# A change to a kernel

A Trainium2 kernel in raw Bass. Each change is traced through the code before it is run; then its result is given, and at the end why.

## The inputs

From the reference program:

~~~python
D_MODEL = 1024
BATCH = 1
SEQ = 128
DEPTH = 1
DEC_BATCH = 1
DEC_SEQ = 512
PAST_LEN = 128
F32 = jnp.float32
GRID_W = 64
D_MIX = 512
A_HEADS = 8
A_HD = 64
A_LORA_W = 64
A_LORA_A = 64
A_LORA_G = 128
B_HEADS = 8
B_HD = 64
WIN_R = 8
WIN_C = 16
C_GROUP = 16
C_GROUPS = D_MIX // C_GROUP
C_STATE = 64
N_EXPERTS = 64
TOP_K = 8
N_GROUPS = 8
TOPK_GROUPS = 4
D_EXPERT = 128
D_SHARED = 128
ROUTED_SCALE = 2.5
LN_EPS = 1e-5
GN_EPS = 64e-5
NEG = -1e30
Q_BLOCK = 128
DN_ALPHA = (2 * DEPTH) ** 0.25
DN_BETA = (8 * DEPTH) ** -0.25
A_COLS = 3 * D_MIX + 2 * A_LORA_W + 2 * A_LORA_A + A_LORA_G
IN_COLS = A_COLS + 3 * D_MIX + D_MIX + 3 * D_MODEL
kernel_name = 'hybrid_rwkv7_natten_s5_moe_diffusion_step'
~~~

The reference program's inputs, by name, type and shape:

~~~text
x_prompt: float32 [1, 128, 1024]
x_sample: float32 [1, 512, 1024]
c: float32 [1, 1024]
cache_na_k: float32 [1, 1, 8, 128, 64]
cache_na_v: float32 [1, 1, 8, 128, 64]
state_rwkv: float32 [1, 1, 2, 8, 64, 64]
state_s5_re: float32 [1, 1, 2, 32, 64]
state_s5_im: float32 [1, 1, 2, 32, 64]
c_ctx: float32 [1024]
w_ada: float32 [1, 1024, 6144]
b_ada: float32 [1, 6144]
w_in: float32 [1, 1024, 7040]
rwkv_mu: float32 [1, 1920]
rwkv_w0: float32 [1, 2, 512]
rwkv_w2: float32 [1, 2, 64, 512]
rwkv_a0: float32 [1, 2, 512]
rwkv_a2: float32 [1, 2, 64, 512]
rwkv_g2: float32 [1, 128, 512]
rwkv_kk: float32 [1, 512]
rwkv_ka: float32 [1, 512]
rwkv_rk: float32 [1, 512]
rwkv_gn_g: float32 [1, 512]
rwkv_gn_b: float32 [1, 512]
na_rpb: float32 [1, 8, 15, 31]
s5_a_re: float32 [1, 2, 32, 64]
s5_a_im: float32 [1, 2, 32, 64]
s5_log_dt: float32 [1, 2, 32]
s5_b_re: float32 [1, 32, 64, 16]
s5_b_im: float32 [1, 32, 64, 16]
s5_c_re: float32 [1, 32, 16, 64]
s5_c_im: float32 [1, 32, 16, 64]
s5_d: float32 [1, 512]
s5_w_glu: float32 [1, 512, 512]
s5_b_glu: float32 [1, 512]
w_branch: float32 [1, 3, 512, 1024]
w_out: float32 [1, 1024, 1024]
ln1_g: float32 [1, 1024]
ln1_b: float32 [1, 1024]
router_w: float32 [1, 1024, 64]
router_bias: float32 [1, 64]
exp_w_gate: float32 [1, 64, 1024, 128]
exp_w_up: float32 [1, 64, 1024, 128]
exp_w_down: float32 [1, 64, 128, 1024]
sh_w_gate: float32 [1, 1024, 128]
sh_w_up: float32 [1, 1024, 128]
sh_w_down: float32 [1, 128, 1024]
ln2_g: float32 [1, 1024]
ln2_b: float32 [1, 1024]
~~~

## The kernel

This version passes the check below. Parts that the changes do not touch are left out, as marked.

~~~python
import itertools
from contextlib import ExitStack
import concourse.bass as bass
from concourse import mybir
from concourse.alu_op_type import AluOpType as ALU
F32 = mybir.dt.float32
F32R = mybir.dt.float32r
I32 = mybir.dt.int32
U32 = mybir.dt.uint32
ACT = mybir.ActivationFunctionType
AX = mybir.AxisListType
ds = bass.ds
P = 128
D = 1024
KT = D // P
TS, TP = 512, 128
N = TS + TP
NT = N // P
MIX = 512
MT = MIX // P
HEADS, HD = 8, 64
ACOLS = 3 * MIX + 2 * 64 + 2 * 64 + 128
RT = ACOLS // P
QCOL, KCOL, VCOL, UCOL, GCOL = ACOLS, ACOLS + MIX, ACOLS + 2 * MIX, ACOLS + 3 * MIX, ACOLS + 4 * MIX
# ... lines 25 to 30 left out
E_N, E_F, TOPK = 64, 128, 8
# ... lines 32 to 58 left out
def ts512(j):
    return ds(j * 512, 512)
# ... lines 61 to 63 left out
G_N, G_CH, G_ST = 32, 16, 64
# ... lines 65 to 69 left out
ROUND = 12582912.0
# ... lines 71 to 74 left out
ZCOLS = ([t * P for t in ZA] + [KCOL + q * P for q in range(MT)] + [QCOL + q * P for q in range(MT)]
# ... lines 76 to 92 left out
def s5_cmul(eng, link, out_re, out_im, xr, xi, yr, yi, t, negate_im=False):
# ... lines 94 to 106 left out
def front_phase(nc, m, a):
    with ExitStack() as ctx:
        def sb(name, shape, dt=F32):
            return ctx.enter_context(nc.sbuf_tensor(name, shape, dt))
        def pb(name, shape):
            return ctx.enter_context(nc.psum_tensor(name, shape, F32))
# ... lines 113 to 128 left out
        def s5b(name, shape):
            return s5c.enter_context(nc.sbuf_tensor(name, shape, F32))
# ... lines 131 to 211 left out
        with nc.Block() as block:
            @block.sync
            def _(sp):
                def tile_in(i):
                    if i < NZ:
                        col = ZCOLS[i]
                    else:
                        col = VCOL + (i % 4) * P
# ... lines 220 to 377 left out
            def _(pe):
                mm, turn = nc.tensor.matmul, nc.tensor.transpose
# ... lines 380 to 396 left out
                def ada_late(tau):
                    for j in LATE_TAU.get(tau, ()):
# ... lines 399 to 403 left out
                        for b in range(2):
                            for c in range(2):
                                col = 2 * (16 + j - 1 + b) + c
# ... lines 407 to 418 left out
                def local(i, d, j4):
# ... lines 420 to 422 left out
                    for j in range(4):
                        jj = 4 * j4 + j
                        for c in range(2):
                            for e in range(2):
                                pr = slice(e * G_ST, (e + 1) * G_ST)
# ... lines 428 to 440 left out
                def lora_mm(n):
                    kind, f, d = lora(n)
                    wt, tile = (w2, LW_T) if kind == 0 else (a2, LA_T)
                    pr = slice(d * HD, (d + 1) * HD)
# ... lines 445 to 549 left out
            def _(act):
# ... lines 551 to 601 left out
                def rooted(f):
                    act.wait_ge(m.r_n_mm, f + 1)
                    if f >= 2:
                        act.wait_ge(m.r_kkn, f - 1)
                    A(rn[:, f % 2, 0:TS], px[0][:], ACT.Sqrt)
                    A(rn[:, f % 2, TS:N], px[1][:, 0:TP], ACT.Sqrt).then_inc(m.r_rt, 1)
# ... lines 608 to 875 left out
def s5_scan(nc, m, a):
    NSL = 2 * NC
    with ExitStack() as ctx:
        def sb(name, shape):
            return ctx.enter_context(nc.sbuf_tensor(name, shape, F32))
# ... lines 881 to 890 left out
        def pb(name, shape):
            return ctx.enter_context(nc.psum_tensor(name, shape, F32))
# ... lines 893 to 907 left out
        with nc.Block() as block:
# ... lines 909 to 967 left out
            def _(act):
# ... lines 969 to 976 left out
                for n in range(16):
                    c, d, j4 = n // 8, n // 4 % 2, n % 4
                    act.wait_ge(m.s_zz_mm, n + 1)
                    nc.scalar.activation(zz[:, c, 4 * j4:4 * j4 + 4, d * NC:(d + 1) * NC], ps_z[:, n % 4, :, 0:NC],
                                         ACT.Identity).then_inc(m.s_zz_sb, 1)
# ... lines 982 to 1020 left out
        with nc.Block() as block:
# ... lines 1022 to 1034 left out
            def _(pe):
                nc.tensor.transpose(ps_g[0:G_ST, 0, 0:P], fin[:].rearrange("p c d j -> p (c d j)"), m.ident[:]).then_inc(m.s_fin_mm, 1)
                pe.wait_ge(m.s_lt, 80)
                def outputs(j4):
# ... lines 1039 to 1045 left out
                    for j in range(4):
                        for d in range(2):
                            for c in range(2):
                                for e in range(2):
                                    pr = slice(e * G_ST, (e + 1) * G_ST)
# ... lines 1051 to 1106 left out
            def _(act):
                def evict(j4):
                    act.wait_ge(m.s_y5_mm, 2 * j4 + 2)
                    nc.scalar.activation(by_token(j4, 1), y_out(j4, 1), ACT.Identity).then_inc(m.s_wt_sb, 1)
# ... lines 1111 to 1134 left out
def rwkv_phase(nc, m, a):
    with ExitStack() as ctx:
        def sb(name, shape):
            return ctx.enter_context(nc.sbuf_tensor(name, shape, F32))
# ... lines 1139 to 1201 left out
def attention_lane(nc, m, a, ctx):
# ... lines 1203 to 1205 left out
    def sb(name, shape):
        return ctx.enter_context(nc.sbuf_tensor(name, shape, F32))
# ... lines 1208 to 1286 left out
    def pe_lane(pe):
# ... lines 1288 to 1297 left out
        for h in range(HEADS):
# ... lines 1299 to 1301 left out
            for i in range(NT):
# ... lines 1303 to 1317 left out
                nc.tensor.transpose(ps_y[:, 0:P], p_sb[:, TS:TS + P], m.ident[:]).then_inc(m.n_tr, 1)
# ... lines 1319 to 1339 left out
        V = nc.vector
# ... lines 1341 to 1382 left out
    def act_lane(act):
        A = nc.scalar.activation
        for o in range(HSLOTS):
            yield
        def out(h, i):
# ... lines 1388 to 1390 left out
            A(y_tok[:, i, h * HD:(h + 1) * HD], ps_y[:, P:P + HD], ACT.Identity, scale=rinv[:]).then_inc(m.n_o, 1)
        for h in range(HEADS):
            for i in range(NT):
# ... lines 1394 to 1401 left out
                if i < QT:
# ... lines 1403 to 1405 left out
                    A(pT[:, 0:TS], ps_x[:], ACT.Identity).then_inc(m.n_pA, 1)
# ... lines 1407 to 1410 left out
def rwkv_units(nc, m, a):
# ... lines 1412 to 1414 left out
    with ExitStack() as ctx:
        def sb(name, shape):
            return ctx.enter_context(nc.sbuf_tensor(name, shape, F32))
# ... lines 1418 to 1434 left out
        bank = [banks[:, i] for i in range(4)]
# ... lines 1436 to 1457 left out
        with nc.Block() as block:
# ... lines 1459 to 1480 left out
            def _(pe):
                mm = nc.tensor.matmul
# ... lines 1483 to 1608 left out
            def _(dve):
                V = nc.vector
                fill = Lane(t_dve(dve), iter(()))
                def scans(n):
# ... lines 1613 to 1619 left out
                    V.tensor_tensor(dm[:], cs[:], cs[:, :, P // 2 - 1:P // 2].to_broadcast([P, MT, P]), ALU.subtract).then_inc(m.c_cs, 1)
                    dve.wait_ge(m.c_cs, n * 2 + 2)
                    V.tensor_tensor(dp[:], dm[:], sig[:], ALU.subtract).then_inc(m.c_d, 1)
                def sums(n):
                    dve.wait_ge(m.c_y, n * 2 + 2)
                    V.tensor_reduce(mv[:, 0], ys[:], AX.X, ALU.add).then_inc(m.c_sum, 1)
                    dve.wait_ge(m.c_sum, n + 1)
                    V.tensor_scalar(mv[:, 1], mv[:, 0], 1.0 / HD, None, ALU.mult).then_inc(m.c_mu, 1)
                def squares(n):
                    dve.wait_ge(m.c_sq, n + 1)
                    V.tensor_reduce(mv[:, 2], yq[:], AX.X, ALU.add).then_inc(m.c_sqs, 1)
# ... lines 1631 to 1707 left out
            def _(act):
# ... lines 1709 to 1730 left out
                for n in range(UNITS):
                    act.wait_ge(m.c_gr, n * 10 + 2)
                    for b in half:
                        A(lo[b], banks[b, 0:2, :, b], ACT.Identity).then_inc(m.c_L, 1)
                    rows, cols = coupling(n % 2)
                    A(lc[rows], banks[rows, 0:2, :, cols], ACT.Identity).then_inc(m.c_L, 1)
# ... lines 1737 to 1740 left out
                    for b, out in ((2, ktok), (3, btok)):
                        act.wait_ge(m.c_kb_mm, n * 2 + b - 1)
                        A(out[:], bank[b][:].rearrange("p q c -> p (q c)"), ACT.Identity).then_inc(m.c_kb, 1)
                    fill(FILL_TURNED[1])
                    for j in range(LJ):
                        for g in range(2):
# ... lines 1747 to 1749 left out
                            A(gg[b, g], bank[g][b, :, 0:HD], ACT.Identity).then_inc(m.c_gsb, 1)
                        if j == LJ - 1:
                            for e in range(2):
                                act.wait_ge(m.c_rh_mm, n * 2 + 2)
                                A(rhs[:, e], bank[2 + e][:, :, 0:HD], ACT.Identity).then_inc(m.c_rh, 1)
# ... lines 1755 to 1763 left out
                    A(un[:], u_ps, ACT.Identity, scale=-1.0).then_inc(m.c_un, 1)
# ... lines 1765 to 1767 left out
                    for e in range(2):
                        act.wait_ge(m.c_y_mm, n * 2 + e + 1)
                        A(ys[:, e:HEADS:2, :], bank[2 + e][:, :, 0:HD], ACT.Identity).then_inc(m.c_y, 1)
# ... lines 1771 to 1774 left out
            def _(pool):
# ... lines 1776 to 1790 left out
                def centre(n):
                    pool.wait_ge(m.c_mu, n + 1)
                    G.tensor_tensor(ys[:], ys[:], mv[:, 1].unsqueeze(2).to_broadcast([P, HEADS, HD]), ALU.subtract).then_inc(m.c_yc, 1)
                def scaled(n):
# ... lines 1795 to 1797 left out
                    G.tensor_tensor(ys[:], ys[:], mv[:, 3].unsqueeze(2).to_broadcast([P, HEADS, HD]), ALU.mult).then_inc(m.c_nrm, 1)
# ... lines 1799 to 1835 left out
def rwkv_finish(nc, m, a):
    with ExitStack() as ctx:
        def sb(name, shape):
            return ctx.enter_context(nc.sbuf_tensor(name, shape, F32))
# ... lines 1840 to 1846 left out
        ps_t = ctx.enter_context(nc.psum_tensor("ps_ft", [P, 2, 512], F32))
# ... lines 1848 to 1850 left out
        with nc.Block() as block:
            @block.sync
            def _(sp):
                sp.dma_start(g2[:], a["rwkv_g2"]).then_inc(m.f_w, 16)
                sp.dma_start(gg_[:], a["rwkv_gn_g"].partition_broadcast(P)).then_inc(m.f_gn, 16)
                sp.dma_start(gb[:], a["rwkv_gn_b"].partition_broadcast(P)).then_inc(m.f_gn, 16)
# ... lines 1857 to 1881 left out
            def _(pool):
                for t in range(NT):
                    if t >= 2:
                        pool.wait_ge(m.f_y, t - 1)
                    nc.gpsimd.tensor_tensor(bv[:, t % 2], m.vt[:, t].rearrange("p (h v) -> p h v", h=HEADS),
                                            m.bon[:, t].unsqueeze(2).to_broadcast([P, HEADS, HD]), ALU.mult).then_inc(m.f_bv, 1)
# ... lines 1888 to 1901 left out
            def _(act):
                for d in range(2):
                    act.wait_ge(m.f_s_mm, d + 1)
                    nc.scalar.activation(so[:, d].rearrange("v h k -> v (h k)"), ps_s[0:HD, d, :], ACT.Identity).then_inc(m.f_s, 1)
                for t in range(NT):
                    act.wait_ge(m.f_t_mm, t + 1)
                    nc.scalar.activation(ya[:, :, t * P:(t + 1) * P], ps_t[:, t % 2, :].rearrange("p (q c) -> p q c", q=MT),
                                         ACT.Identity).then_inc(m.f_t, 1)
# ... lines 1910 to 1913 left out
def merge_phase(nc, m, a):
    FT = D // P
    NH = N // 2
    ORDER = [(n, f) for n in (1, 2, 0) for f in range(FT)]
    LAST = len(ORDER)
    mT = m.mT
    with ExitStack() as c2:
        def sb2(name, shape, dt=F32):
# ... lines 1922 to 1928 stand in the diff
        gs = h2_flat[:, 4 * MIX:4 * MIX + 4 * N].rearrange("p (r n) -> p r n", r=4)
        pb_0, pb_1 = (c2.enter_context(nc.psum_tensor(x, [P, 2, 512], F32)) for x in ("ps_b0", "ps_b1"))
        (m.g_y0, m.g_y1, m.g_y2, m.g_w0, m.g_w1, m.g_w2, m.g_w3, m.g_s0, m.g_s1, m.g_s2, m.g_s3, m.g_yhi, m.g_ylo, m.g_whi,
         m.g_wlo, m.g_b_mm, m.g_pr, m.g_sum, m.o_w, m.o_x, m.o_g) = sems(
            nc, m, "g_y0 g_y1 g_y2 g_w0 g_w1 g_w2 g_w3 g_s0 g_s1 g_s2 g_s3 g_yhi g_ylo g_whi g_wlo g_b_mm g_pr g_sum "
            "o_w o_x o_g")
# ... lines 1935 to 1938 left out
        with nc.Block() as block:
            @block.sync
            def _(sp):
                for t, (n, f) in enumerate(ORDER):
# ... lines 1943 to 1953 left out
                    if t % 3 == 2:
                        sp.dma_start(m.wo[:, t // 3], w_out[:, t // 3]).then_inc(m.o_w, 16)
# ... lines 1956 to 1978 left out
            def _(act):
                A = nc.scalar.activation
                def rounded(t):
# ... lines 1982 to 1984 left out
                    A(w_hi[:, t % 2], w[:, t % 4], ACT.Identity).then_inc(m.g_whi, 1)
                def branch(b):
                    act.wait_ge(y_land[b], 16)
                    if b == 2:
                        act.wait_ge(m.g_b_mm, FT)
                    A(y_hi[:, b % 2], y_in[:, b % 2], ACT.Identity).then_inc(m.g_yhi, 1)
# ... lines 1991 to 1998 stand in the diff
                    if t + 1 < LAST:
                        rounded(t + 1)
                    if t % FT == FT - 3 and t // FT < 2:
                        branch(t // FT + 1)
                act.dma_start(m.x1[:, 0:NT - 1], a["x_sample"].rearrange("(t p) d -> p t d", p=P)).then_inc(m.o_x, 16)
                act.dma_start(m.x1[:, NT - 1], a["x_prompt"]).then_inc(m.o_x, 16)
            @block.vector
            def _(dve):
# ... lines 2007 to 2011 left out
                for t, (n, f) in enumerate(ORDER):
# ... lines 2013 to 2020 left out
                    if t >= FT:
                        dve.wait_ge(m.g_pr, t + 1)
                        V.tensor_tensor(mT[:, f], mT[:, f], pr[:, b], ALU.add).then_inc(m.g_sum, 1)
# ... lines 2024 to 2033 left out
JOBS = (N * TOPK + E_N * (SLOTS - 1)) // SLOTS + 1
JG = 4
GROUPS = (JOBS + JG - 1) // JG
JCOLS = JG * GROUPS + JG
def residual_router_phase(nc, m, a):
    FT = D // P
    GE = E_N // EGROUPS
    mT = m.mT
    SELECT = ((0, 2), (2, 4), (4, 5))
# ... lines 2043 to 2050 stand in the diff
        m8 = sb("ro_m8", [P, NT, EGROUPS, 8])
        top, gates, slot = m.top, m.gates, m.slot
        grp, rank = sb("ro_grp", [P, NT, EGROUPS]), sb("ro_rank", [P, NT, EGROUPS])
        gt, eq = sb("ro_gt", [P, NT, EGROUPS, EGROUPS]), sb("ro_eq", [P, NT, EGROUPS, EGROUPS])
        low = sb("ro_low", [P, EGROUPS, EGROUPS])
        sm = sb("ro_sum", [P, NT])
        before, ones = sb("ro_before", [P, P]), sb("ro_ones", [P, P])
        col_i, tok_i = sb("ro_coli", [P, P], I32), sb("ro_toki", [P, NT * TOPK + 1], I32)
        col, tok = sb("ro_col", [P, P]), sb("ro_tok", [P, NT * TOPK + 1])
        cnt, nb, end, start = (sb(x, [P, E_N]) for x in ("ro_cnt", "ro_nb", "ro_end", "ro_start"))
        pl, job, place = (sb(x, [P, NT, TOPK]) for x in ("ro_pl", "ro_job", "ro_place"))
        hot_p = wo[:].rearrange("p k c -> p (k c)")[:, 0:NT * TOPK * P].rearrange("p (q c) -> p q c", q=NT * TOPK)
        hot_j = mT[:].rearrange("p k n -> p (k n)")[:, 0:NT * TOPK * JCOLS].rearrange("p (q c) -> p q c", q=NT * TOPK)
        je = sb("ro_je", [P, 2])
        wg, wu, wd = sb("sh_wg", [P, KT, E_F]), sb("sh_wu", [P, KT, E_F]), sb("sh_wd", [P, D])
        sg, hu, hh = sb("sh_sg", [P, N]), sb("sh_hu", [P, N]), sb("sh_hh", [P, N])
        ps_o = ctx.enter_context(nc.psum_tensor("ps_mo", [P, 2, D], F32))
# ... lines 2068 to 2085 stand in the diff
                sp.dma_start(wu[:], a["sh_w_up"].rearrange("(k p) f -> p k f", p=P)).then_inc(m.u_w, 16)
                sp.dma_start(wd[:], a["sh_w_down"]).then_inc(m.u_wd, 16)
                for t in range(NT):
                    sp.wait_ge(m.o_h2, t + 1)
                    sp.dma_start(m.h2_dram[t * P:(t + 1) * P, :], h2[:, t % 2]).then_inc(m.o_hw[t % 2], 16)
                sp.wait_ge(m.o_hw[0], 16 * ((NT + 1) // 2))
                sp.wait_ge(m.o_hw[1], 16 * (NT // 2))
            @block.gpsimd
            def _(pool):
# ... lines 2095 to 2099 left out
                G.iota(tok_i[:, 0:NT * TOPK].rearrange("p (t j) -> p t j", t=NT), pattern=[[TOPK * P, NT], [1, TOPK]], base=1,
                       channel_multiplier=TOPK)
                G.iota(tok_i[:, NT * TOPK:], pattern=[[0, 1]], base=0, channel_multiplier=1).then_inc(m.t_iota, 1)
                pool.wait_ge(m.t_iota, 1)
                G.affine_select(out=low[:], in_=low[:], compare_op=ALU.is_ge, fill=0.0, base=-1,
                                pattern=[[1, EGROUPS], [-1, EGROUPS]], channel_multiplier=0)
                G.affine_select(out=before[:], in_=before[:], compare_op=ALU.is_ge, fill=0.0, base=-1,
# ... lines 2107 to 2112 stand in the diff
                    G.tensor_tensor(x, x, lng[:], ALU.mult).then_inc(m.o_pl, 1)
                    pool.wait_ge(m.o_pl, t + 1)
                    G.tensor_tensor(x, x, lnb[:], ALU.add).then_inc(m.o_ln, 1)
                for c, sl in enumerate(halves):
# ... lines 2117 to 2122 stand in the diff
                def project(t):
                    if t >= 2:
                        pe.wait_ge(m.o_tp, t - 1)
                    for h in range(2):
                        for k in range(FT):
                            last = mm(ps_o[:, t % 2, ts512(h)], mT[:, k, t * P:(t + 1) * P], wo[:, k, ts512(h)],
                                      start=(k == 0), stop=(k == FT - 1))
                    last.then_inc(m.o_mm, 1)
                def turn(t):
                    pe.wait_ge(m.o_h2, t + 1)
                    for h in range(2):
                        if t:
                            pe.wait_ge(m.o_ht, 2 * t + h - 1)
                        for k in range(4):
                            last = nc.tensor.transpose(ps_t[:, h, k * P:(k + 1) * P],
                                                       h2[:, t % 2, (4 * h + k) * P:(4 * h + k + 1) * P], m.ident[:])
                        last.then_inc(m.o_t_mm, 1)
                def logits(t):
# ... lines 2141 to 2157 stand in the diff
                    if t:
                        turn(t - 1)
# ... lines 2160 to 2169 stand in the diff
                        mm(ps_c[:, t, :], ones[:], chosen[:, u, :], start=(u == 0), stop=False)
                    mm(ps_c[:, t, :], before[:], chosen[:, t, :], start=(t == 0), stop=True)
# ... lines 2172 to 2193 stand in the diff
                def rooted(t):
                    act.wait_ge(m.o_sqv, t + 1)
                    A(mv[:, t, 3:4], mv[:, t, 2:3], ACT.Sqrt).then_inc(m.o_sq, 1)
                def turned(t):
                    for h in range(2):
                        act.wait_ge(m.o_t_mm, 2 * t + h + 1)
                        A(m.h2T[:, 4 * h:4 * h + 4, t * P:(t + 1) * P], ps_t[:, h].rearrange("p (k c) -> p k c", k=4),
                          ACT.Identity).then_inc(m.o_ht, 1)
                def scored(t0, t1):
# ... lines 2203 to 2211 stand in the diff
                turned(NT - 1)
                scored(4, 5)
                for c, sl in enumerate(halves):
# ... lines 2215 to 2229 stand in the diff
                    dve.wait_ge(m.o_mm, t + 1)
                    V.tensor_tensor(tp[:, t % 2], ps_o[:, t % 2], g1[:, c], ALU.mult).then_inc(m.o_tp, 1)
                    dve.wait_ge(m.o_tp, t + 1)
                    link(V.scalar_tensor_tensor(x, x, ALPHA, tp[:, t % 2], ALU.mult, ALU.add))
                    norm_stats(V, dve, link, m, x, st[:, t], mv[:, t], m.o_sqv, m.o_sq, t)
                    V.tensor_scalar(x, x, mv[:, t, 0:1], mv[:, t, 3:4], ALU.subtract, ALU.mult).then_inc(m.o_nrm, 1)
                def modulate(t):
                    c = t // (NT - 1)
                    dve.wait_ge(m.o_ln, t + 1)
                    if t >= 2:
                        dve.wait_ge(m.o_t_mm, 2 * t - 2)
                        dve.wait_ge(m.o_hw[t % 2], 16 * (t // 2))
                    link(V.tensor_tensor(h2[:, t % 2], m.x1[:, t], s2[:, c], ALU.mult))
                    V.tensor_tensor(h2[:, t % 2], h2[:, t % 2], b2[:, c], ALU.add).then_inc(m.o_h2, 1)
                def select(i):
                    t0, t1 = SELECT[i]
                    n, T = t1 - t0, slice(t0, t1)
                    dve.wait_ge(m.t_sc, i + 1)
                    if i == 0:
                        dve.wait_ge(m.t_b, 16)
                        dve.wait_ge(m.t_const, 1)
                    link(V.tensor_tensor(sel[:, T], sc[:, T], rb[:].unsqueeze(1).to_broadcast([P, n, E_N]), ALU.add))
                    for t in range(t0, t1):
                        for g in range(EGROUPS):
                            last = V.max(m8[:, t, g], sel[:, t, g * GE:(g + 1) * GE])
                    link(last)
                    link(V.tensor_tensor(grp[:, T], m8[:, T, :, 0], m8[:, T, :, 1], ALU.add))
                    for t in range(t0, t1):
                        gj = grp[:, t].unsqueeze(1).to_broadcast([P, EGROUPS, EGROUPS])
                        gi = grp[:, t].unsqueeze(2).to_broadcast([P, EGROUPS, EGROUPS])
                        V.tensor_tensor(gt[:, t], gj, gi, ALU.is_gt)
                        last = V.tensor_tensor(eq[:, t], gj, gi, ALU.is_equal)
                    link(last)
                    link(V.tensor_tensor(eq[:, T], eq[:, T], low[:].unsqueeze(1).to_broadcast([P, n, EGROUPS, EGROUPS]), ALU.mult))
                    link(V.tensor_tensor(gt[:, T], gt[:, T], eq[:, T], ALU.add))
                    link(V.tensor_reduce(rank[:, T], gt[:, T], AX.X, ALU.add))
                    link(V.tensor_scalar(rank[:, T], rank[:, T], TOPG - 0.5, None, ALU.is_lt))
                    rk = rank[:, T].unsqueeze(3).to_broadcast([P, n, EGROUPS, GE])
                    s4 = sel[:, T].rearrange("p t (g e) -> p t g e", g=EGROUPS)
                    link(V.tensor_tensor(s4, s4, rk, ALU.mult))
                    link(V.tensor_scalar(rank[:, T], rank[:, T], -1.0, -NEG, ALU.add, ALU.mult))
                    link(V.tensor_tensor(s4, s4, rk, ALU.add))
                    for t in range(t0, t1):
                        last = V.max(top[:, t], sel[:, t])
                    link(last)
                    for t in range(t0, t1):
# ... lines 2276 to 2290 stand in the diff
                link(V.tensor_reduce(sm[:], gates[:], AX.X, ALU.add))
                link(V.reciprocal(sm[:], sm[:]))
                link(V.tensor_scalar(sm[:], sm[:], ROUTED_SCALE, None, ALU.mult))
                V.tensor_tensor(gates[:], gates[:], sm[:].unsqueeze(2).to_broadcast([P, NT, E_N]), ALU.mult)
                dve.wait_ge(m.t_cnt, 1)
                link(V.tensor_scalar(cnt[:], ps_c[:, NT, :], SLOTS / 2 - 0.5, 1.0 / SLOTS, ALU.add, ALU.mult))
                link(V.tensor_scalar(nb[:], cnt[:], ROUND, None, ALU.add))
                link(V.tensor_scalar(nb[:], nb[:], -ROUND, None, ALU.add))
# ... lines 2299 to 2304 stand in the diff
                    last = V.max(top[:, t], slot[:, t])
                link(last)
                link(V.tensor_scalar(pl[:], top[:], -SLOTS / 2 - 0.5, 1.0 / SLOTS, ALU.add, ALU.mult))
                link(V.tensor_scalar(job[:], pl[:], ROUND, None, ALU.add))
                link(V.tensor_scalar(job[:], job[:], -ROUND, None, ALU.add))
                link(V.scalar_tensor_tensor(place[:], job[:], -float(SLOTS), top[:], ALU.mult, ALU.add))
                link(V.tensor_scalar(place[:], place[:], -1.0, None, ALU.add))
                dve.wait_ge(m.o_mm, NT)
                for t in range(NT):
# ... lines 2314 to 2336 stand in the diff
            return ctx.enter_context(nc.sbuf_tensor(name, shape, dt))
# ... lines 2338 to 2344 stand in the diff
        scr = sb("me_scr", [P, 3])
        pick = sb("me_pick", [P, NT, TOPK, E_N])
        ps_x = ctx.enter_context(nc.psum_tensor("ps_jx", [P, 2, D], F32))
        ps_g, ps_u = (ctx.enter_context(nc.psum_tensor(x, [P, 512], F32)) for x in ("ps_jg", "ps_ju"))
        ps_d = ctx.enter_context(nc.psum_tensor("ps_jd", [P, D], F32))
        w_land, d_land, x_land = (sems(nc, m, " ".join(f"{x}{s}" for s in range(JG))) for x in ("j_w", "j_d", "j_x"))
# ... lines 2351 to 2355 left out
        def run(eng, group, more=0):
            end = eng.value_load(m.last_group[0:1, 0:1], min_val=0, max_val=GROUPS - 1)
# ... lines 2358 to 2363 left out
        with nc.Block() as block:
            @block.sync
            def _(sp):
                def group(i):
                    for s in range(JG):
                        n = i * JG + s
                        e = sp.value_load(m.jobs[0:1, ds(n, 1)], min_val=0, max_val=E_N - 1)
                        wait(sp, m.j_up, n - (JG - 1))
                        sp.dma_start(wg[:, s], gate_w[ds(e, 1)].rearrange("e p k f -> p (e k) f")).then_inc(w_land[s], 16)
                        sp.dma_start(wu[:, s], up_w[ds(e, 1)].rearrange("e p k f -> p (e k) f")).then_inc(w_land[s], 16)
                        wait(sp, m.j_dn, n - (JG - 1))
                        sp.dma_start(wd[:, s], a["exp_w_down"][ds(e, 1)].rearrange("e f d -> f (e d)")).then_inc(d_land[s], 16)
                run(sp, group)
            @block.gpsimd
            def _(pool):
# ... lines 2379 to 2381 left out
                def gather(s, n):
                    wait(pool, m.j_turn, n - (JG - 1))
# ... lines 2384 to 2387 left out
                    G.indirect_dma_start(xg[:, s], None, m.h2_dram, bass.IndirectOffsetOnAxis(ids[:, s:s + 1], axis=0),
                                         bounds_check=N - 1, oob_is_err=False).then_inc(x_land[s], 16)
                def scatter(i, s):
                    n, b = i * JG + s, s % 2
# ... lines 2392 to 2396 left out
                    absorb(1)
                    G.indirect_dma_start(m.yj_dram, bass.IndirectOffsetOnAxis(outs[:, b:b + 1], axis=0), yb[:, b], None,
                                         bounds_check=N * TOPK - 1, oob_is_err=False).then_inc(y_out[b], 16)
                def group(i):
                    for s in range(JG):
# ... lines 2402 to 2408 stand in the diff
                for s in range(JG):
                    pool.wait_ge(x_land[s], end * 16 + 32)
                for b in range(2):
                    pool.wait_ge(y_out[b], end * 32 + 32)
            @block.tensor
            def _(pe):
                mm = nc.tensor.matmul
                def turn(i, s, n):
                    pe.wait_ge(x_land[s], i * 16 + 16)
                    wait(pe, m.j_xt, n - 1)
                    for k in range(KT):
                        last = nc.tensor.transpose(ps_x[:, s % 2, k * P:(k + 1) * P], xg[:, s, k:D:KT], m.ident[:])
# ... lines 2421 to 2429 left out
                def down(i, s, n):
                    pe.wait_ge(d_land[s], i * 16 + 16)
                    pe.wait_ge(m.j_hh, n + 1)
                    wait(pe, m.j_y, n)
                    for h in range(2):
                        last = mm(ps_d[:, ts512(h)], hh[:], wd[:, s, ts512(h)], start=True, stop=True)
                    last.then_inc(m.j_dn, 1)
# ... lines 2437 to 2446 left out
                end = run(pe, group)
                down(end, JG - 1, end * JG + (JG - 1))
            @block.scalar
            def _(act):
                def turned(s, n):
                    act.wait_ge(m.j_turn, n + 1)
                    wait(act, m.j_up, n - 1)
                    nc.scalar.activation(xT[:, s], ps_x[:, s].rearrange("p (k c) -> p k c", k=KT), ACT.Identity).then_inc(m.j_xt, 1)
# ... lines 2455 to 2464 left out
                for c in range(2):
                    act.dma_start(m.g2[:, c], m.mods_dram[c, GATE2 * D:(GATE2 + 1) * D].partition_broadcast(P)).then_inc(m.j_vec, 16)
                act.dma_start(m.ln2g[:], a["ln2_g"].partition_broadcast(P)).then_inc(m.j_vec, 16)
                act.dma_start(m.ln2b[:], a["ln2_b"].partition_broadcast(P)).then_inc(m.j_vec, 16)
# ... lines 2469 to 2471 left out
            def _(dve):
                V = nc.vector
                def mul(n):
                    dve.wait_ge(m.j_sg, n + 1)
                    wait(dve, m.j_dn, n)
                    V.tensor_tensor(hh[:], sg[:], ps_u[:, 0:P], ALU.mult).then_inc(m.j_hh, 1)
# ... lines 2478 to 2498 left out
                end = run(dve, group)
                rows(end, JG - 1)
def combine_phase(nc, m, a):
    with ExitStack() as ctx:
        def sb(name, shape, dt=F32):
            return ctx.enter_context(nc.sbuf_tensor(name, shape, dt))
# ... lines 2505 to 2507 left out
        g2, lng, lnb = m.g2, m.ln2g, m.ln2b
# ... lines 2509 to 2516 left out
        with nc.Block() as block:
            @block.sync
            def _(sp):
                y_tok = m.yj_dram.rearrange("(t p j) d -> t p j d", p=P, j=TOPK)
                for q in range(2 * NT):
                    if q >= NR:
                        t, h = (q - NR) // 2, q % 2
                        sp.wait_ge(m.e_mm, 2 * t + h + 1)
                        if h:
                            sp.wait_ge(m.e_used, (t + 1) * (TOPK - BYPE))
                    sp.dma_start(rows[:, q % NR], y_tok[q // 2, :, (q % 2) * HALF:(q % 2 + 1) * HALF, :]).then_inc(m.e_land[q % NR], 16)
            @block.gpsimd
            def _(pool):
                def weights(t):
                    if t >= 2:
                        pool.wait_ge(m.e_mm, 2 * (t - 1))
                    nc.gpsimd.tensor_tensor(diag[:, t % 2], m.ident[:].unsqueeze(1).to_broadcast([P, BYPE, P]),
                                            m.gj[:, t, 0:BYPE].unsqueeze(2).to_broadcast([P, BYPE, P]), ALU.mult).then_inc(m.e_dg, 1)
                for t in range(2):
                    weights(t)
                for t in range(NT):
                    x = m.acc[:, t]
                    pool.wait_ge(m.e_nrm, t + 1)
                    nc.gpsimd.tensor_tensor(x, x, lng[:], ALU.mult).then_inc(m.e_pl, 1)
                    pool.wait_ge(m.e_pl, t + 1)
                    nc.gpsimd.tensor_tensor(x, x, lnb[:], ALU.add).then_inc(m.e_ln, 1)
                    pool.wait_ge(m.e_ln, t + 1)
                    o = a["y_prompt"] if t == NT - 1 else a["y_sample"][t * P:(t + 1) * P, :]
                    pool.dma_start(o, m.acc[:, t]).then_inc(m.e_out, 16)
# ... lines 2546 to 2569 left out
            def _(dve):
                V = nc.vector
                link = Chain(dve, m.e_dve)
                for t in range(NT):
# ... lines 2574 to 2580 left out
                    dve.wait_ge(m.e_used, (t + 1) * (TOPK - BYPE))
# ... lines 2582 to 2589 left out
def build(nc, a):
# ... lines 2591 to 2605 left out
    with ExitStack() as ctx:
        m.phase_sems = []
        def sb(stack, name, shape):
            return stack.enter_context(nc.sbuf_tensor(name, shape, F32))
        m.ident = sb(ctx, "ident", [P, P])
# ... lines 2611 to 2629 left out
        with ExitStack() as tail:
            m.x1 = sb(tail, "x1", [P, NT, D])
            m.mT = sb(tail, "mT", [P, D // P, N])
            m.h2T = sb(tail, "h2T", [P, KT, N])
            m.acc = sb(tail, "acc", [P, NT, D])
            m.gj = sb(tail, "gj", [P, NT, TOPK])
            m.slot, m.gates = sb(tail, "ro_slot", [P, NT, E_N]), sb(tail, "ro_gates", [P, NT, E_N])
# ... lines 2637 to 2646 stand in the diff
                residual_router_phase(nc, m, a)
            clear_sems(nc, m)
            m.g2 = sb(tail, "cb_g2", [P, 2, D])
            m.ln2g, m.ln2b = sb(tail, "cb_lng", [P, D]), sb(tail, "cb_lnb", [P, D])
            moe_phase(nc, m, a)
            clear_sems(nc, m)
            combine_phase(nc, m, a)
_INS = {
    "x_prompt": (TP, D), "x_sample": (TS, D), "c": (1, D), "cache_na_k": (HEADS, 128, HD),
    "cache_na_v": (HEADS, 128, HD), "state_rwkv": (2, HEADS, HD, HD), "state_s5_re": (2, 32, 64),
    "state_s5_im": (2, 32, 64), "c_ctx": (D,), "w_ada": (D, 6 * D), "b_ada": (6 * D,), "w_in": (D, GCOL + 3 * D),
# ... lines 2658 to 2685 left out
~~~

## The check

Each version is built for the chip and then run in the instruction-level simulator with its race detector on. The run must end, and the outputs must be finite and agree with the reference within bounds. A version can fail by a data race, a semaphore race, a deadlock, NaN or inf, wrong values, a read of memory that it has not written, or a refusal by the build. The simulator fills memory that was never written with NaN and refuses most reads of bytes that still belong to an earlier tile.

## Change 1, to the kernel above

~~~diff
--- before.py
+++ after.py
@@ -1922,7 +1922,7 @@
             return c2.enter_context(nc.sbuf_tensor(name, shape, dt))
         y_hi, y_lo = sb2("mg_yh", [P, 2, MT, N], F32R), sb2("mg_yl", [P, 2, MT, N], F32R)
         w_hi, w_lo = sb2("mg_wh", [P, 2, MT, P], F32R), sb2("mg_wl", [P, 2, MT, P], F32R)
-        pr = sb2("mg_pr", [P, 2, N])
+        pr = m.xg[:].rearrange("p s d -> p (s d)")[:, 0:2 * N].rearrange("p (b n) -> p b n", b=2)
         y_in = m.acc[:].rearrange("p t d -> p (t d)")[:, 0:2 * MT * N].rearrange("p (b k n) -> p b k n", b=2, k=MT)
         h2_flat = m.h2T[:].rearrange("p k n -> p (k n)")
         w = h2_flat[:, 0:4 * MIX].rearrange("p (r k c) -> p r k c", r=4, k=MT)
@@ -1991,8 +1991,6 @@
                 for row, which in ((m.g1, GATE1), (m.s2, SCALE2), (m.b2, SHIFT2)):
                     for c in range(2):
                         act.dma_start(row[:, c], m.mods_dram[c, which * D:(which + 1) * D].partition_broadcast(P)).then_inc(m.o_g, 16)
-                act.dma_start(m.lng[:], a["ln1_g"].partition_broadcast(P)).then_inc(m.o_g, 16)
-                act.dma_start(m.lnb[:], a["ln1_b"].partition_broadcast(P)).then_inc(m.o_g, 16)
                 rounded(0)
                 branch(0)
                 for t in range(LAST):
@@ -2043,8 +2041,9 @@
     with ExitStack() as ctx:
         def sb(name, shape, dt=F32):
             return ctx.enter_context(nc.sbuf_tensor(name, shape, dt))
-        wo, g1, s2, b2, lng, lnb = m.wo, m.g1, m.s2, m.b2, m.lng, m.lnb
-        h2, tp = sb("mg_h2", [P, 2, D]), sb("mg_tp", [P, 2, D])
+        wo, g1, s2, b2 = m.wo, m.g1, m.s2, m.b2
+        lng, lnb = sb("mg_lng", [P, D]), sb("mg_lnb", [P, D])
+        h2, tp = m.xg[:, 0:2], m.xg[:, 2:4]
         st, mv = sb("mg_st", [P, NT, 2, 6]), sb("mg_mv", [P, NT, 4])
         rw, rb = sb("ro_w", [P, KT, E_N]), sb("ro_b", [P, E_N])
         sc, sel, rep, chosen = (sb(x, [P, NT, E_N]) for x in ("ro_sc", "ro_sel", "ro_rep", "ro_ch"))
@@ -2068,18 +2067,20 @@
         ps_t = ctx.enter_context(nc.psum_tensor("ps_mtr", [P, 2, 512], F32))
         ps = ctx.enter_context(nc.psum_tensor("ps_ro", [P, NT, E_N], F32))
         ps_c = ctx.enter_context(nc.psum_tensor("ps_rc", [P, NT + 1, E_N], F32))
-        ps_j = ps_t[:, 0, :]
+        ps_j, ps_je = ps_t[:, 0, :], ps_t[:, 1, :]
         pg = {(0, 0): ps_o[:, 1, 0:TS], (1, 0): ps_o[:, 1, TS:2 * TS], (0, 1): ps_o[:, 0, 0:TP], (1, 1): ps_o[:, 0, TS:TS + TP]}
         halves = (slice(0, TS), slice(TS, N))
-        (m.o_h2, m.o_hw0, m.o_hw1, m.o_mm, m.o_dve, m.o_sq, m.o_nrm, m.o_ln, m.o_t_mm, m.o_ht, m.o_tp, m.o_pl, m.o_sqv,
+        (m.o_h2, m.o_hw0, m.o_hw1, m.o_mm, m.o_dve, m.o_sq, m.o_nrm, m.o_ln, m.o_t_mm, m.o_ht, m.o_tp, m.o_pl, m.o_sqv, m.o_lv,
          m.t_w, m.t_b, m.t_mm, m.t_sc, m.t_iota, m.t_const, m.t_dve, m.t_ch, m.t_cnt, m.t_hot, m.t_tid, m.t_je, m.t_row,
          m.u_w, m.u_wd, m.u_up, m.u_sg, m.u_hu, m.u_hh, m.u_dn, m.u_acc) = sems(
-            nc, m, "o_h2 o_hw0 o_hw1 o_mm o_dve o_sq o_nrm o_ln o_t_mm o_ht o_tp o_pl o_sqv t_w t_b t_mm t_sc t_iota t_const "
+            nc, m, "o_h2 o_hw0 o_hw1 o_mm o_dve o_sq o_nrm o_ln o_t_mm o_ht o_tp o_pl o_sqv o_lv t_w t_b t_mm t_sc t_iota t_const "
             "t_dve t_ch t_cnt t_hot t_tid t_je t_row u_w u_wd u_up u_sg u_hu u_hh u_dn u_acc")
         m.o_hw = [m.o_hw0, m.o_hw1]
         with nc.Block() as block:
             @block.sync
             def _(sp):
+                sp.dma_start(lng[:], a["ln1_g"].partition_broadcast(P)).then_inc(m.o_lv, 16)
+                sp.dma_start(lnb[:], a["ln1_b"].partition_broadcast(P)).then_inc(m.o_lv, 16)
                 sp.dma_start(rw[:], a["router_w"].rearrange("(k p) e -> p k e", p=P)).then_inc(m.t_w, 16)
                 sp.dma_start(rb[:], a["router_bias"].partition_broadcast(P)).then_inc(m.t_b, 16)
                 sp.dma_start(wg[:], a["sh_w_gate"].rearrange("(k p) f -> p k f", p=P)).then_inc(m.u_w, 16)
@@ -2107,6 +2108,7 @@
                                 pattern=[[1, P]], channel_multiplier=-1)
                 G.tensor_copy(col[:], col_i[:])
                 G.tensor_copy(tok[:], tok_i[:]).then_inc(m.t_const, 1)
+                pool.wait_ge(m.o_lv, 32)
                 for t in range(NT):
                     x = m.x1[:, t]
                     pool.wait_ge(m.o_nrm, t + 1)
@@ -2117,6 +2119,10 @@
                     pool.wait_ge(m.u_sg, c + 1)
                     pool.wait_ge(m.u_hu, c + 1)
                     G.tensor_tensor(hh[:, sl], sg[:, sl], hu[:, sl], ALU.mult).then_inc(m.u_hh, 1)
+                pool.wait_ge(m.o_t_mm, 2 * NT)
+                pool.wait_ge(m.o_hw[0], 16 * ((NT + 1) // 2))
+                pool.wait_ge(m.o_hw[1], 16 * (NT // 2))
+                G.memset(m.xg[:], 0.0)
             @block.tensor
             def _(pe):
                 mm = nc.tensor.matmul
@@ -2141,17 +2147,22 @@
                     if t == 0:
                         pe.wait_ge(m.t_w, 16)
                     pe.wait_ge(m.o_ht, 2 * t + 2)
+                    if t in (2, 4):
+                        pe.wait_ge(m.t_sc, t // 2)
                     for k in range(KT):
                         last = mm(ps[:, t, :], m.h2T[:, k, t * P:(t + 1) * P], rw[:, k, :], start=(k == 0), stop=(k == KT - 1))
                     last.then_inc(m.t_mm, 1)
-                def shared_up(c):
-                    if c == 0:
+                def shared_up(c, n):
+                    if c == 0 and n == 0:
                         pe.wait_ge(m.u_w, 32)
-                    pe.wait_ge(m.o_tp, NT - 1 + c)
-                    for n, w in ((0, wg), (1, wu)):
-                        for k in range(KT):
-                            last = mm(pg[n, c], w[:, k, :], m.h2T[:, k, halves[c]], start=(k == 0), stop=(k == KT - 1))
-                    last.then_inc(m.u_up, 1)
+                        pe.wait_ge(m.o_tp, NT - 1)
+                        pe.wait_ge(m.o_ht, 2 * NT - 2)
+                    if c == 1 and n == 0:
+                        pe.wait_ge(m.o_tp, NT)
+                    for k in range(KT):
+                        last = mm(pg[n, c], (wg, wu)[n][:, k, :], m.h2T[:, k, halves[c]], start=(k == 0), stop=(k == KT - 1))
+                    if n == 1:
+                        last.then_inc(m.u_up, 1)
                 pe.wait_ge(m.o_w, 16 * FT)
                 for t in range(NT):
                     project(t)
@@ -2160,10 +2171,10 @@
                     if t >= 2:
                         logits(t - 2)
                 logits(NT - 2)
-                shared_up(0)
+                shared_up(0, 0)
                 turn(NT - 1)
                 logits(NT - 1)
-                shared_up(1)
+                shared_up(0, 1)
                 pe.wait_ge(m.t_ch, len(SELECT))
                 for t in range(NT):
                     for u in range(t):
@@ -2172,22 +2183,36 @@
                 for u in range(NT):
                     last = mm(ps_c[:, NT, :], ones[:], chosen[:, u, :], start=(u == 0), stop=(u == NT - 1))
                 last.then_inc(m.t_cnt, 1)
-                pe.wait_ge(m.u_wd, 16)
-                pe.wait_ge(m.u_hh, 2)
-                for t in range(NT):
+                for n in range(2):
+                    shared_up(1, n)
+                pe.wait_ge(m.t_je, 1)
+                nc.tensor.transpose(ps_je[0:2, 0:P], je[:], m.ident[:]).then_inc(m.t_row, 1)
+                def down(t):
+                    if t == 0:
+                        pe.wait_ge(m.u_wd, 16)
+                        pe.wait_ge(m.u_hh, 1)
+                    if t == NT - 1:
+                        pe.wait_ge(m.u_hh, 2)
                     for h in range(2):
                         n = 2 * t + h
-                        if n >= 2:
-                            pe.wait_ge(m.u_acc, n - 1)
-                        mm(ps_o[:, 1, ts512(h)], hh[:, t * P:(t + 1) * P], wd[:, ts512(h)], start=True, stop=True).then_inc(m.u_dn, 1)
-                for t in range(NT):
+                        if n >= 4:
+                            pe.wait_ge(m.u_acc, n - 3)
+                        elif n == 2:
+                            pe.wait_ge(m.u_hu, 2)
+                        mm(ps_o[:, (t + 1) % 2, ts512(h)], hh[:, t * P:(t + 1) * P], wd[:, ts512(h)],
+                           start=True, stop=True).then_inc(m.u_dn, 1)
+                def placed(t):
                     pe.wait_ge(m.t_hot, t + 1)
                     for j in range(TOPK):
                         q = t * TOPK + j
                         last = mm(ps_j[:, 0:JCOLS], hot_p[:, q, :], hot_j[:, q, :], start=(q == 0), stop=(q == NT * TOPK - 1))
-                last.then_inc(m.t_tid, 1)
-                pe.wait_ge(m.t_je, 1)
-                nc.tensor.transpose(ps_j[0:2, P:2 * P], je[:], m.ident[:]).then_inc(m.t_row, 1)
+                    if t == NT - 1:
+                        last.then_inc(m.t_tid, 1)
+                down(0)
+                for t in range(1, NT):
+                    down(t)
+                    placed(t - 1)
+                placed(NT - 1)
             @block.scalar
             def _(act):
                 A = nc.scalar.activation
@@ -2203,9 +2228,9 @@
                     act.wait_ge(m.t_mm, t1)
                     A(sc[:, t0:t1], ps[:, t0:t1], ACT.Sigmoid).then_inc(m.t_sc, 1)
                 for t in range(NT):
-                    rooted(t)
                     if t:
                         turned(t - 1)
+                    rooted(t)
                     if t == 3:
                         scored(0, 2)
                 scored(2, 4)
@@ -2215,15 +2240,16 @@
                     act.wait_ge(m.u_up, c + 1)
                     A(sg[:, sl], pg[0, c], ACT.Silu).then_inc(m.u_sg, 1)
                     A(hu[:, sl], pg[1, c], ACT.Identity).then_inc(m.u_hu, 1)
-                for n in range(2 * NT):
-                    act.wait_ge(m.u_dn, n + 1)
-                    A(m.acc[:, n // 2, ts512(n % 2)], ps_o[:, 1, ts512(n % 2)], ACT.Identity).then_inc(m.u_acc, 1)
+                for t in range(NT):
+                    for n in (2 * t, 2 * t + 1):
+                        act.wait_ge(m.u_dn, n + 1)
+                        A(m.acc[:, n // 2, ts512(n % 2)], ps_o[:, (n // 2 + 1) % 2, ts512(n % 2)], ACT.Identity).then_inc(m.u_acc, 1)
             @block.vector
             def _(dve):
                 V = nc.vector
                 link = Chain(dve, m.o_dve)
                 dve.wait_ge(m.o_x, 32)
-                dve.wait_ge(m.o_g, 128)
+                dve.wait_ge(m.o_g, 96)
                 link(V.tensor_scalar_add(s2[:], s2[:], 1.0))
                 def residual(t):
                     x, c = m.x1[:, t], t // (NT - 1)
@@ -2276,15 +2302,14 @@
                         last = V.match_replace(rep[:, t], top[:, t], sel[:, t], 3.0 * NEG)
                     link(last)
                     V.tensor_scalar(chosen[:, T], rep[:, T], 2.0 * NEG, None, ALU.is_lt).then_inc(m.t_ch, 1)
-                for t in range(NT - 1):
-                    residual(t)
+                for t in range(NT):
                     if t:
                         modulate(t - 1)
-                select(0)
-                residual(NT - 1)
-                modulate(NT - 2)
+                    if t == NT - 1:
+                        select(0)
+                    residual(t)
+                select(1)
                 modulate(NT - 1)
-                select(1)
                 select(2)
                 dve.wait_ge(m.t_ch, len(SELECT))
                 link(V.tensor_tensor(gates[:], chosen[:], sc[:], ALU.mult))
@@ -2299,6 +2324,14 @@
                 link(V.tensor_tensor_scan(end[:], ones[:, 0:E_N], nb[:], 0.0, ALU.mult, ALU.add))
                 link(V.tensor_tensor(start[:], end[:], nb[:], ALU.subtract))
                 link(V.tensor_scalar(start[:], start[:], float(SLOTS), 1.0, ALU.mult, ALU.add))
+                link(V.tensor_scalar(cnt[:], end[:], tok[:, NT * TOPK:], None, ALU.is_le))
+                link(V.tensor_reduce(je[:, 0:1], cnt[:], AX.X, ALU.add))
+                link(V.tensor_scalar(je[:, 0:1], je[:, 0:1], E_N - 1.0, None, ALU.min))
+                link(V.tensor_scalar(je[:, 1:2], end[:, E_N - 1:E_N], -0.5 - JG / 2, 1.0 / JG, ALU.add, ALU.mult))
+                link(V.tensor_scalar(je[:, 1:2], je[:, 1:2], ROUND, None, ALU.add))
+                V.tensor_scalar(je[:, 1:2], je[:, 1:2], -ROUND, None, ALU.add).then_inc(m.t_je, 1)
+                dve.wait_ge(m.t_je, 1)
+                V.tensor_copy(m.last_group[:], je[0:1, 1:2])
                 link(V.tensor_tensor(slot[:], ps_c[:, 0:NT, :], start[:].unsqueeze(1).to_broadcast([P, NT, E_N]), ALU.add))
                 link(V.tensor_tensor(slot[:], slot[:], chosen[:], ALU.mult))
                 for t in range(NT):
@@ -2314,23 +2347,15 @@
                     Q = slice(t * TOPK, (t + 1) * TOPK)
                     V.tensor_tensor(hot_p[:, Q, :], col[:].unsqueeze(1).to_broadcast([P, TOPK, P]),
                                     place[:, t, :].unsqueeze(2).to_broadcast([P, TOPK, P]), ALU.is_equal)
-                    link(V.tensor_tensor(hot_j[:, Q, :], col[:, 0:JCOLS].unsqueeze(1).to_broadcast([P, TOPK, JCOLS]),
-                                         job[:, t, :].unsqueeze(2).to_broadcast([P, TOPK, JCOLS]), ALU.is_equal))
-                    V.tensor_tensor(hot_j[:, Q, :], hot_j[:, Q, :], tok[:, Q].unsqueeze(2).to_broadcast([P, TOPK, JCOLS]),
-                                    ALU.mult).then_inc(m.t_hot, 1)
-                link(V.tensor_scalar(cnt[:], end[:], tok[:, NT * TOPK:], None, ALU.is_le))
-                link(V.tensor_reduce(je[:, 0:1], cnt[:], AX.X, ALU.add))
-                link(V.tensor_scalar(je[:, 0:1], je[:, 0:1], E_N - 1.0, None, ALU.min))
-                link(V.tensor_scalar(je[:, 1:2], end[:, E_N - 1:E_N], -0.5 - JG / 2, 1.0 / JG, ALU.add, ALU.mult))
-                link(V.tensor_scalar(je[:, 1:2], je[:, 1:2], ROUND, None, ALU.add))
-                V.tensor_scalar(je[:, 1:2], je[:, 1:2], -ROUND, None, ALU.add).then_inc(m.t_je, 1)
-                dve.wait_ge(m.t_je, 1)
-                V.tensor_copy(m.last_group[:], je[0:1, 1:2])
+                    for j in range(TOPK):
+                        q = t * TOPK + j
+                        last = V.tensor_scalar(hot_j[:, q, :], col[:, 0:JCOLS], job[:, t, j:j + 1], tok[:, q:q + 1], ALU.is_equal, ALU.mult)
+                    last.then_inc(m.t_hot, 1)
+                dve.wait_ge(m.t_row, 1)
+                V.tensor_copy(m.jobs[:], ps_je[0:1, 0:P])
                 dve.wait_ge(m.t_tid, 1)
-                dve.wait_ge(m.t_row, 1)
                 link(V.tensor_scalar(m.row[:], ps_j[:, 0:JCOLS], -1.0, None, ALU.add))
                 V.tensor_single_scalar(m.tid[:], m.row[:], 3, ALU.arith_shift_right)
-                V.tensor_copy(m.jobs[:], ps_j[0:1, P:2 * P])
 def moe_phase(nc, m, a):
     with ExitStack() as ctx:
         def sb(name, shape, dt=F32):
@@ -2338,7 +2363,7 @@
         wg, wu = sb("me_wg", [P, JG, KT, E_F]), sb("me_wu", [P, JG, KT, E_F])
         wd = sb("me_wd", [P, JG, D])
         ids, outs = sb("me_ids", [P, JG], I32), sb("me_outs", [P, 2], I32)
-        xg = sb("me_xg", [P, JG, D])
+        xg = m.xg
         xT = sb("me_xT", [P, 2, KT, P])
         sg, hh = sb("me_sg", [P, P]), sb("me_hh", [P, P])
         yb = sb("me_yb", [P, 2, D])
@@ -2402,7 +2427,6 @@
                         gather(s, i * JG + s)
                         if not (isinstance(i, int) and i == 0):
                             scatter(i - 1, s)
-                G.memset(xg[:], 0.0)
                 G.memset(scr[:], 0.0).then_inc(m.j_scr, 1)
                 pool.wait_ge(m.j_scr, 1)
                 end = run(pool, group, 1)
@@ -2637,10 +2661,10 @@
             m.top = sb(tail, "ro_top", [P, NT, 8])
             m.row, m.tid = (tail.enter_context(nc.sbuf_tensor(x, [P, JCOLS], I32)) for x in ("row", "tid"))
             m.jobs, m.last_group = (tail.enter_context(nc.sbuf_tensor(x, [1, w], I32)) for x, w in (("jobs", P), ("last_group", 1)))
+            m.xg = sb(tail, "me_xg", [P, JG, D])
             with ExitStack() as out:
                 m.wo = sb(out, "mg_wo", [P, D // P, D])
                 m.g1, m.s2, m.b2 = (sb(out, x, [P, 2, D]) for x in ("mg_g1", "mg_s2", "mg_b2"))
-                m.lng, m.lnb = sb(out, "mg_lng", [P, D]), sb(out, "mg_lnb", [P, D])
                 clear_sems(nc, m)
                 merge_phase(nc, m, a)
                 nc.all_engine_barrier()
~~~

### Trace

1. The hunks in order.
 - merge: `pr` moves onto `m.xg[:, 0:2*N]`; the `lng`/`lnb` loads leave the scalar queue, so `o_g` ends at 96.
 - router: `lng`, `lnb` become phase-local, and `h2`, `tp` become halves of `m.xg`.
 - `ps_je` is `ps_t` bank 1; `o_lv` is new; sync loads lng/lnb.
 - Pool waits `o_lv` 32, then at its end three waits and a memset of `m.xg`.
 - PE: `logits` waits on `t_sc`; `shared_up(c, n)` is split; the `je` transpose moves early; `down` alternates `ps_o` halves and interleaves with `placed`.
 - ACT: `turned` precedes `rooted`; the eviction source alternates.
 - DVE: `o_g` 96; the loop is reordered; `je` comes early; `hot_j` is built by `tensor_scalar`; `jobs` reads `ps_je`.
 - moe: `xg = m.xg` and the memset is dropped. build: `m.xg` goes into `tail`.

2. `pr` on `m.xg`. The size is 2·640 = 1280 floats against 4·1024 = 4096, so it fits. `m.xg` is F32, like the old `pr`. `nc.all_engine_barrier()` follows merge, so `h2` and `tp` writes in the router come after the last `pr` read. Slices `m.xg[:, 0:2]` and `[:, 2:4]` have shape [P, 2, D], as before.

3. Space. `m.xg` adds 16 KiB to `tail`. Merge loses `pr` (5 KiB) and lng/lnb (8 KiB): net +3 KiB. The router loses `h2`, `tp` (16 KiB) and keeps lng/lnb: net 0. moe loses its own xg: net 0. Combine carries +16 KiB, but its own buffers stand in left-out lines. In merge the printed buffers are y_hi/y_lo 2·2·4·640·4 = 40 KiB, w_hi/w_lo 8 KiB, x1 20, mT 20, h2T 20, acc 20, slot/gates 2.5, wo 32, g1/s2/b2 24, xg 16: 202.5 KiB. Other entries are gj 160 B, top 160 B, and row/tid, where JOBS = (5120+64·(SLOTS-1))//SLOTS+1. With SLOTS = 128, JOBS is 104, GROUPS 26 and JCOLS 108, giving 864 B; jobs takes 512 B and last_group a few bytes. ident is 512 B. That is 207,360 + 160 + 160 + 864 + 512 + 4 + 512 = 209,572 bytes, plus padding and unseen persistent buffers in lines 2611–2629. The Trainium skill's SBUF page gives about 208 KiB, 212,992 bytes, usable. About 3.3 KiB remains. Bonus and value tiles (`m.vt`, `m.bon`) belong to an earlier stack as far as is printed. Before the change merge stood near 201.7 KiB.

4. Router space: x1, mT, h2T, acc 80; slot/gates 2.5; xg 16; wo 32; g1/s2/b2 24; lng/lnb 8; rw 2; wg/wu/wd 12; sg/hu/hh 7.5; four [5,64] tiles 5; gt/eq 2.5; before/ones/col/col_i 2; remaining small tiles roughly 4. The sum is about 198 KiB, and the net change is zero.

5. DVE loop. Trips: residual(0); modulate(0), residual(1); modulate(1), residual(2); modulate(2), residual(3); modulate(3), select(0), residual(4); select(1); modulate(4); select(2). Modulate(2) waits `o_t_mm` 2, turn(0), and `o_hw[0]` 16. Turn(0) follows project(1) on PE. Project(1) needs nothing of tp; project(2) waits `o_tp` 1.
 PE's middle trip is project(t), turn(t-1), logits(t-2). Modulate(3) waits `o_t_mm` 4, turn(1), which follows project(2), and project(2) needs `o_tp` 1: done. Turn(1) waits `o_ht` 1 and 2 from turned(0). ACT order is rooted(0), turned(0), rooted(1), turned(1), rooted(2). turned(0) needs turn(0), which needs `o_h2` 1 from modulate(0). That runs before residual(1), whose root comes after. No cycle.

6. Does select(0) close a cycle? It waits `t_sc` 1. ACT: turned(2), rooted(3), scored(0,2), then turned(3), rooted(4). scored(0,2) waits `t_mm` 2, logits(1), in PE trip 3: project(3), turn(2), logits(1). Turn(2) needs modulate(2), before residual(3). rooted(3) needs residual(3), before select(0). Closed. PE trip 4: project(4) waits `o_tp` 3, turn(3) needs modulate(3), logits(2) waits `t_sc` 1 and `o_ht` 6 from turned(2). turned(3) then needs turn(3), whose h=0 wait is `o_ht` 5 and h=1 wait 6. rooted(4) follows with residual(4).

7. select(1) waits `t_sc` 2 before modulate(4). scored(2,4) follows rooted(4) on ACT and waits `t_mm` 4, logits(3). PE: logits(3) runs after trip 4, waits `o_ht` 8 from turned(3), already ahead on ACT, then shared_up(0,0), turn(4). logits(3) does not need modulate(4). Then logits(4) waits `t_sc` 2 and `o_ht` 10 by turned(4). The order holds, with SELECT pairs matching scored counts 1, 2, 3.

8. Why the new `t_sc` waits: `ps` is [5,64] floats, one bank. logits(2) writes while ACT reads rows 0:2 unless ordered; t=2 waits 1. logits(3) precedes scored(2,4) through `t_mm` 4. t=4 waits 2. Each group in the bank is finished before the next `start`, so no open group is lost.

9. `ps_o` banks. project(t) writes half t%2. shared_up(0,·) writes half 1, two banks (TS=512 each), after `o_tp` 4, so project(3)'s half 1 is read. shared_up(1,·) writes half 0 at columns 0 and 512, two banks, after `o_tp` 5. `o_ht` 8 covers h2T columns 0:512; for c=1, logits(4) already waited `o_ht` 10. ps_c work between needs `t_ch` 3, with no loop through shared_up.

10. `down`. t=0 writes half 1, waits `u_hh` 1. Pool's hh(0) waits `u_sg` 1 and `u_hu` 1, so both reads of half 1 are done. t=1 writes half 0, n=2 waits `u_hu` 2; ACT's sg(1) is before hu(1) in strict FIFO, so half 0's reads are done as well. n=4 waits `u_acc` 1, n=5 waits 2, n=9 waits 6: matching n-4 evicted. down(1) uses hh columns 128:256, in half 0. down(4) waits `u_hh` 2. ACT parity (n//2+1)%2 equals PE's (t+1)%2.
 ACT engages: half c=1 needs `u_up` 2, before `t_je`, so no cycle there.

11. PE `t_je` wait: DVE reaches je after `t_cnt` 1, already issued. `t_row` fires after the transpose into `ps_t` bank 1. Bank 1 was last read by turned(4) h=1; `o_ht` 10 was waited. Bank 0's placed() likewise. The `jobs` copy reads partition 0 of bank 1, while PE writes bank 0. `ps_je[0:2, 0:P]` fits. The je row 0 holds counts, as before.
 `cnt` is reused after nb was computed with linked waits. The last je operation waits only `t_je`; `slot` does not touch je. `ps_c` reads by DVE come after `t_cnt`.

12. `hot_j`: `tensor_scalar(col, job[:, t, j:j+1], tok[:, q:q+1], is_equal, mult)` has two F32 pointers, the same dtype. It equals the old two-step product. `job` was written by a linked op before place. `col` and `tok` come from Pool through `t_const`. `hot_j` overlays mT, guarded by `o_mm` NT. Each hot_j write is disjoint; `last` completes after hot_p on the in-order engine, the same form as the earlier increment. Is the mT overlay read by PE only after `t_hot`? Yes, placed(t) waits t+1.

13. `lng`/`lnb`: Pool waits `o_lv` 32 before its first multiply. DVE's `o_g` 96 equals 3·2·16.

14. The memset of `m.xg`. Readers and writers of h2: DVE modulate writes, PE turns (`o_t_mm` 10 covers), sync stores (`o_hw` 48 and 32 cover). For tp: DVE writes tp and `scalar_tensor_tensor` reads it in residual(4). Pool's `o_ln` path waited `o_nrm` 5, which follows the linked read of tp[4%2]. Writes of h2 by modulate(4) precede `o_h2` 5 and turn(4). After it, does moe order its gather? Pool writes xg by DMA after the memset, on the same queue. The skill warns that Pool program order does not order cores. `nc.Block` end and `clear_sems` stand between, and moe's first gather may run only after those. Their bodies are left out, yet the passing code depends on them for handing over acc and row between phases.

15. The moe name `xg` is [P, JG, D] F32, unchanged. Router stack teardown does not free `m.xg`. The allocation of g2, ln2g, ln2b in `tail` after `out` closes is stack-ordered.

16. Weighing. Deadlock, bank and count checks close. The riskiest new access is Pool's memset over `h2`/`tp`, closed by `o_nrm` 5, `pool.wait_ge(m.o_t_mm, 2 * NT)` and the `o_hw` waits. The residual doubt is merge's space and unseen allocations. The forecast is a pass.

Verdict before the run: it passes the check (chance of passing: 77 in 100).

### Result

The version passed the check. It also gave the right result on a Trainium2 chip.

## Why change 1 passed

A near version failed with a data race:

~~~text
PsumBankConflict: PSUM bank conflict (core 0): PE WRITE(ps_ro) and the earlier Activation READ(ps_ro) both use PSUM bank 6, partitions 0-31, and nothing orders them: the earlier instruction is Activation instruction #686 and engine PE is only synchronized with Activation instructions through #685.
Prior Instruction I-14526 : ACT Activation wait:S[t_mm]>=2 out=[dt.float32@ro_sc_set:[[320, 128], [1, 128]]] in=[dt.float32@ps_ro_set:[[320, 128], [1, 128]], 0, 1, 0] func=ActivationFunctionType.Sigmoid  update:S[t_sc]++1
[cut]
~~~

From that version to this one:

~~~diff
--- before.py
+++ after.py
@@ -2148,4 +2148,6 @@
                         pe.wait_ge(m.t_w, 16)
                     pe.wait_ge(m.o_ht, 2 * t + 2)
+                    if t in (2, 4):
+                        pe.wait_ge(m.t_sc, t // 2)
                     for k in range(KT):
                         last = mm(ps[:, t, :], m.h2T[:, k, t * P:(t + 1) * P], rw[:, k, :], start=(k == 0), stop=(k == KT - 1))
@@ -2227,7 +2229,7 @@
                     A(sc[:, t0:t1], ps[:, t0:t1], ACT.Sigmoid).then_inc(m.t_sc, 1)
                 for t in range(NT):
-                    rooted(t)
                     if t:
                         turned(t - 1)
+                    rooted(t)
                     if t == 3:
                         scored(0, 2)
~~~

The riskiest spot is `ps_ro`, `[P, NT, E_N]` in float32: 5·64·4 = 1280 bytes, so all five token tiles share one 2 KiB bank. ACT's `scored(0, 2)` reads tiles 0 and 1 while PE goes on to write tile 2 in `logits(2)`. The columns are disjoint, but the PSUM skill page states the rule by bank and 32-partition quadrant, not by address.

The line that keeps it right is `if t in (2, 4): pe.wait_ge(m.t_sc, t // 2)`. `logits(2)` waits for `t_sc` 1, the increment of the first Sigmoid, and `logits(4)` waits for 2. `logits(3)` needs no wait of its own: it follows `logits(2)`'s wait for the first Sigmoid on PE, and `scored(2, 4)` waits for `t_mm` 4.

The near version lacks that wait and has `rooted(t)` before `turned(t - 1)`. Its message names a PE write of `ps_ro` against Activation #686, the Sigmoid with `wait:S[t_mm]>=2`, with PE synchronized only through #685. That fits `logits(2)`, whose only ACT wait there is `o_ht` 6, met by `turned(2)`.

The reorder alone does not put PE after the Sigmoid. Even with `rooted(4)` ahead of `turned(3)`, DVE's `modulate(3)` comes before `residual(4)`, so either order appears free of a cycle (not run).

The trace in hindsight. Step 8 decided it: one bank, and the `t_sc` waits order PE after the Sigmoid.
Step 9 holds: each half of `ps_o` is two banks, and `o_tp` 4 covers the read of project(3)'s half 1. The false words are in step 11: "The last je operation waits only `t_je`"; the last je operation increments `t_je`, and the copy to `last_group` waits on it.
Step 14 rests on left-out lines for the handover to moe, and step 3's SLOTS = 128 is a guess. The pass settles the space doubt and, for this run, the handover. Step 12's `o_mm` guard holds.

To carry over. When PE work is interleaved with evictions of a PSUM tile, check by bank and quadrant, not by column, that each write is ordered after the read, through its own wait or an earlier one on PE.
